# A change to a kernel

A Trainium2 kernel in Tile for eight cores. Each change is traced through the code before it is run; then its result is given, and at the end why.

## The inputs

From the reference program:

~~~python
D_MODEL = 1024
BATCH = 1
SEQ = 256
DEPTH = 1
D_RNN = 1024
RNN_HEADS = 16
RNN_HEAD_DIM = D_RNN // RNN_HEADS
CONV_WIDTH = 4
LRU_C = 8.0
D_SG = 1024
SG_GROUPS = 8
SG_GROUP_DIM = D_SG // SG_GROUPS
SG_CHUNK = 128
N_EXPERTS = 32
TOP_K = 4
D_EXPERT = 1024
SWIGLU_LIMIT = 7.0
SWIGLU_ALPHA = 1.702
MOE_BLOCK = 256
EPS = 1e-6
N_MOD = 6
IN_SPLITS = (D_RNN, 2 * D_RNN, 2 * D_RNN + D_SG, 2 * D_RNN + 2 * D_SG, 2 * D_RNN + 2 * D_SG + D_MODEL)
D_IN = 2 * D_RNN + 2 * D_SG + 2 * D_MODEL
kernel_name = "hybrid_rglru_gmlp_moe_adaln"
_first_inputs = setup_float32
_narrow_inputs = setup_float32
~~~

The reference program's inputs, by name, type and shape, before any split over the cores:

~~~text
x: bfloat16 [1, 256, 1024]
c: bfloat16 [1, 1024]
ada_w: bfloat16 [1, 1024, 6144]
ada_b: bfloat16 [1, 6144]
norm1_g: bfloat16 [1, 1024]
w_in: bfloat16 [1, 1024, 6144]
conv_w: bfloat16 [1, 4, 1024]
conv_b: bfloat16 [1, 1024]
lru_wa: bfloat16 [1, 16, 64, 64]
lru_ba: bfloat16 [1, 1024]
lru_wx: bfloat16 [1, 16, 64, 64]
lru_bx: bfloat16 [1, 1024]
lru_lam: bfloat16 [1, 1024]
sg_ln_g: bfloat16 [1, 1024]
sg_ln_b: bfloat16 [1, 1024]
sg_ws: bfloat16 [1, 8, 128, 128]
sg_bs: bfloat16 [1, 8, 128]
w_br_rnn: bfloat16 [1, 1024, 1024]
w_br_sg: bfloat16 [1, 1024, 1024]
w_out: bfloat16 [1, 1024, 1024]
norm2_g: bfloat16 [1, 1024]
w_router: bfloat16 [1, 1024, 32]
b_router: bfloat16 [1, 32]
w_gu: bfloat16 [1, 32, 1024, 2048]
b_gu: bfloat16 [1, 32, 2048]
w_down: bfloat16 [1, 32, 1024, 1024]
b_down: bfloat16 [1, 32, 1024]
final_g: bfloat16 [1024]
~~~

## The kernel

This version passes the check below.

~~~python
from contextlib import ExitStack
from concourse import mybir, bass
C3 = ("core_a", "core_b", "hbm")
BF = mybir.dt.bfloat16
F32 = mybir.dt.float32
A = mybir.AluOpType
F = mybir.ActivationFunctionType
EPS = 1e-6
G8 = [list(range(8))]
def input_shard_spec():
    last = (None, C3)
    return {
        "c": last, "ada_w": (None, C3, None),
        "conv_w": (None, None, C3), "conv_b": last, "lru_ba": last, "lru_bx": last, "lru_lam": last,
        "sg_ln_g": last, "sg_ln_b": last,
        "lru_wa": (None, C3, None, None), "lru_wx": (None, C3, None, None),
        "sg_ws": (None, C3, None, None), "sg_bs": (None, C3, None),
        "w_br_rnn": (None, None, C3), "w_br_sg": (None, None, C3), "w_out": (None, None, C3),
        "w_router": (None, C3, None),
        "w_gu": (None, C3, None, None), "b_gu": (None, C3, None),
        "w_down": (None, C3, None, None), "b_down": (None, C3, None),
    }
def kernel(tc, ins, outs):
    nc = tc.nc
    V, S, PE, PL, SY = nc.vector, nc.scalar, nc.tensor, nc.gpsimd, nc.sync
    out = outs[0][0]
    def sync_dep(later, earlier):
        tc.add_manual_dep(later.ins, earlier.ins.name,
                          mybir.DependencyInfo(mybir.DependencyClass.Sync, mybir.DependencyReason.DATA),
                          reason="pace the loads")
    issued = []
    def load(dst, src, depth=3):
        d = SY.dma_start(out=dst, in_=src)
        if len(issued) >= depth:
            sync_dep(d, issued[-depth])
        issued.append(d)
        return d
    coll = {}
    def gather(pairs):
        cc = coll["cc"]
        for d, s, pat in pairs:
            sem = cc.sems[coll["n"]]
            coll["n"] += 1
            kind = "rearrange" if pat.startswith("R (S") else "repeat"
            inc = cc.remote_dma_broadcast_einops(d, s, remote_sem=sem, **{kind: pat}, **({"sizes": {"a": 16}} if "a" in pat.replace("R", "") else {}))
            cc.wait_inc(sem, inc, acquire=[d])
    with ExitStack() as es:
        wpool = es.enter_context(tc.sbuf_pool(name="wts", bufs=1))
        kp = es.enter_context(tc.sbuf_pool(name="keep", bufs=1))
        maa = kp.tile([128, 8, 16], F32, name="maa")
        mab = kp.tile([128, 8, 32], F32, name="mab")
        sta = kp.tile([128, 8, 4], F32, name="sta")
        L0a = kp.tile([128, 8, 32], F32, name="L0a")
        plA = kp.tile([128, 8, 66], F32, name="plA")
        R1 = kp.tile([128, 8, 256], BF, name="R1")
        R2 = kp.tile([128, 8, 256], BF, name="R2")
        R3 = kp.tile([128, 8, 256], BF, name="R3")
        coll["cc"] = es.enter_context(tc.collective(replica_groups=G8, sems=12, shared_outs=[t[:] for t in (maa, mab, sta, L0a, plA, R1, R2, R3)]))
        coll["n"] = 0
        pid_sp = SY.partition_id()
        pid_v = V.partition_id()
        identf = kp.tile([128, 128], F32, name="identf")
        ident = kp.tile([128, 128], BF, name="ident")
        upper = kp.tile([128, 128], BF, name="upper")
        onesb = kp.tile([128, 128], BF, name="onesb")
        onesf = kp.tile([128, 128], F32, name="onesf")
        iota1 = kp.tile([128, 128], F32, name="iota1")
        epsc = kp.tile([128, 1], F32, name="epsc")
        tiny = kp.tile([128, 1], F32, name="tiny")
        V.memset(onesf[:], 1.0)
        V.memset(epsc[:], EPS)
        V.memset(tiny[:], 1e-30)
        V.memset(onesb[:], 1.0)
        A2 = kp.tile([128, 8], F32, name="A2")
        own = kp.tile([128, 7], F32, name="own")
        modf = kp.tile([128, 56], F32, name="modf")
        gt2b = kp.tile([128, 1024], BF, name="gt2b")
        bguT = kp.tile([128, 4, 2, 8], F32, name="bguT")
        xres = kp.tile([128, 2, 8, 128], BF, name="xres")
        fgb = kp.tile([128, 256], BF, name="fgb")
        bdn = kp.tile([4, 1024], BF, name="bdn")
        bgr = kp.tile([64, 128], BF, name="bgr")
        brb = kp.tile([128, 32], BF, name="brb")
        ws2 = kp.tile([128, 32], F32, name="ws2")
        gt1h = kp.tile([128, 1], F32, name="gt1h")
        xTo = kp.tile([128, 256], BF, name="xTo")
        wob = kp.tile([128, 8, 128], BF, name="wob")
        msb = kp.tile([128, 256], BF, name="msb")
        L0p = kp.tile([128, 32], F32, name="L0p")
        Sel = kp.tile([128, 2, 32], BF, name="Sel")
        Bq = kp.tile([128, 128], F32, name="Bq")
        wtiles = {}
        def load_expert(e, wpool, n):
            for s in range(4):
                for g in range(2):
                    for kh in range(2):
                        t = wpool.tile([128, 4, 256], BF, name="wgu", tag="wgu", bufs=16 * n)
                        c0 = g * 1024 + s * 256
                        load(t[:], ins["w_gu"][0, e, kh * 512:(kh + 1) * 512, c0:c0 + 256].rearrange("(k p) f -> p k f", p=128), 4)
                        wtiles["gu", e, s, g, kh] = t
            for h in range(2):
                for f in range(4):
                    t = wpool.tile([128, 2, 512], BF, name="wdn", tag="wdn", bufs=8 * n)
                    load(t[:], ins["w_down"][0, e, f * 256:(f + 1) * 256, h * 512:(h + 1) * 512].rearrange("(k p) d -> p k d", p=128), 4)
                    wtiles["dn", e, h, f] = t
        def small(dst, src):
            return SY.dma_start(out=dst, in_=src)
        with tc.sbuf_pool(name="early", bufs=1) as ep, tc.psum_pool(name="ps1", bufs=1) as pp:
            vsa = ep.tile([57, 128], BF, name="vsa")
            vsb = ep.tile([16, 128], BF, name="vsb")
            cT = ep.tile([128, 1], BF, name="cT")
            x = [ep.tile([128, 1024], BF, name=f"x{b}") for b in range(2)]
            xj = ep.tile([128, 2, 128], BF, name="xj")
            adaw = ep.tile([128, 6144], BF, name="adaw")
            win = ep.tile([128, 6, 8, 128], BF, name="win")
            wbr = ep.tile([128, 8, 128], BF, name="wbr")
            wbs = ep.tile([128, 8, 128], BF, name="wbs")
            wsl = ep.tile([128, 128], BF, name="wsl")
            lnb = ep.tile([128, 128], BF, name="lnb")
            bsr = ep.tile([1, 128], BF, name="bsr")
            wabd = ep.tile([128, 128], BF, name="wabd")
            wxbd = ep.tile([128, 128], BF, name="wxbd")
            wrj = ep.tile([128, 32], BF, name="wrj")
            xp = ep.tile([128, 259], F32, name="xp")
            V.memset(xp[:, 0:3], 0.0)
            PL.affine_select(out=identf[:], in_=onesf[:], pattern=[[-1, 128]], compare_op=A.is_equal, fill=0.0, base=0, channel_multiplier=1)
            PL.memset(wabd[:], 0.0)
            PL.memset(wxbd[:], 0.0)
            wv = ins["w_in"][0].rearrange("(k p) c -> p k c", p=128)
            def ada(q):
                load(adaw[:, q * 1024:(q + 1) * 1024], ins["ada_w"][0, :, q * 1024:(q + 1) * 1024])
            def wi(i):
                load(win[:, i], wv[:, :, bass.ds(pid_sp * 128 + i * 1024, 128)])
            small(cT[:], ins["c"].rearrange("o p -> p o"))
            S.dma_start(out=x[0][:], in_=ins["x"][0, 0:128, :])
            S.dma_start(out=x[1][:], in_=ins["x"][0, 128:256, :])
            small(vsa[56:57, :], ins["lru_lam"][:, :])
            small(vsa[0:48, :], ins["ada_b"][0].rearrange("(r c) -> r c", c=128))
            ada(0)
            small(vsa[48:56, :], ins["norm1_g"][0].rearrange("(r c) -> r c", c=128))
            ada(1)
            wi(0)
            small(vsb[8:12, :], ins["conv_w"][0])
            small(vsb[12:13, :], ins["conv_b"][:, :])
            small(vsb[13:14, :], ins["lru_ba"][:, :])
            wi(3)
            small(vsb[14:15, :], ins["lru_bx"][:, :])
            small(vsb[15:16, :], ins["sg_ln_g"][:, :])
            small(vsb[0:8, :], ins["norm2_g"][0].rearrange("(r c) -> r c", c=128))
            wi(1)
            wi(2)
            for h in range(2):
                PL.dma_start(out=wabd[h * 64:(h + 1) * 64, h * 64:(h + 1) * 64], in_=ins["lru_wa"][0, h])
                PL.dma_start(out=wxbd[h * 64:(h + 1) * 64, h * 64:(h + 1) * 64], in_=ins["lru_wx"][0, h])
            PL.dma_start(out=wsl[:], in_=ins["sg_ws"][0, 0])
            PL.dma_start(out=lnb[:], in_=ins["sg_ln_b"][0:1, :].to_broadcast([128, 128]))
            ada(2)
            small(bsr[:], ins["sg_bs"][0])
            ada(3)
            small(wrj[:], ins["w_router"][0])
            ada(4)
            small(brb[:], ins["b_router"][0:1, :].to_broadcast([128, 32]))
            ada(5)
            wi(4)
            wi(5)
            load(wbs[:], ins["w_br_sg"][0].rearrange("(p k) c -> p k c", k=8))
            load(wbr[:], ins["w_br_rnn"][0].rearrange("(p k) c -> p k c", k=8))
            load(wob[:], ins["w_out"][0].rearrange("(p k) c -> p k c", k=8))
            small(bgr[:], ins["b_gu"][0].rearrange("e (f p) -> (e f) p", p=128))
            small(bdn[:], ins["b_down"][0])
            for e in range(2):
                load_expert(e, wpool, 2)
                for q in (2 * e, 2 * e + 1):
                    small(fgb[q * 32:(q + 1) * 32, :], ins["final_g"][q * 256:(q + 1) * 256].unsqueeze(0).to_broadcast([32, 256]))
            ms_ = es.enter_context(ExitStack())
            ms_.enter_context(tc.manual_schedule(engines={mybir.EngineType.PE, mybir.EngineType.Activation, mybir.EngineType.DVE, mybir.EngineType.Pool}))
            EXPLN = "natural_log_exp_and_others"
            S.preload_act_table_set(EXPLN)
            V.tensor_copy(out=ident[:], in_=identf[:])
            PL.affine_select(out=upper[:], in_=onesb[:], pattern=[[1, 128]], compare_op=A.is_gt, fill=0.0, base=0, channel_multiplier=-1)
            PL.memset(xres[:], 0.0)
            PL.iota(iota1[:], pattern=[[1, 128]], base=1, channel_multiplier=0, allow_small_or_imprecise_dtypes=True)
            ss = ep.tile([128, 2], F32, name="ss")
            rs = ep.tile([128, 2], F32, name="rs")
            scr = [ep.tile([128, 1024], BF, name=f"scr{b}") for b in range(2)]
            cth = ep.tile([128, 1], F32, name="cth")
            csil = ep.tile([128, 1], BF, name="csil")
            S.activation(cth[:], cT[:], F.Exp, scale=-1.0)
            V.tensor_scalar(out=cth[:], in0=cth[:], scalar1=1.0, scalar2=None, op0=A.add)
            V.reciprocal(out=cth[:], in_=cth[:])
            V.tensor_tensor(out=csil[:], in0=cth[:], in1=cT[:], op=A.mult)
            S.activation(scr[0][:], x[0][:], F.Square, accum_out=ss[:, 0:1])
            V.scalar_tensor_tensor(out=scr[1][:], in0=x[1][:], scalar=1.0, in1=x[1][:], op0=A.mult, op1=A.mult, accum_out=ss[:, 1:2])
            for b in range(2):
                S.activation(rs[:, b:b + 1], ss[:, b:b + 1], F.Ln, scale=1.0 / 1024, bias=epsc[:])
                S.activation(rs[:, b:b + 1], rs[:, b:b + 1], F.Exp, scale=-0.5)
            xn = [ep.tile([128, 1024], BF, name=f"xn{b}") for b in range(2)]
            for b in range(2):
                V.tensor_scalar(out=xn[b][:], in0=x[b][:], scalar1=rs[:, b:b + 1], scalar2=None, op0=A.mult)
            def mod_part(lo, hi, nm, ma):
                mp = pp.tile([128, hi - lo], F32, name="mp" + nm, tag="sm", bufs=2)
                for r in range(lo, hi):
                    PE.matmul(mp[:, r - lo:r - lo + 1], lhsT=adaw[:, r * 128:(r + 1) * 128], rhs=csil[:], start=True, stop=True)
                ms = ep.tile([128, hi - lo], F32, name="ms" + nm)
                V.tensor_copy(out=ms[:], in_=mp[:])
                gather([(ma[:], ms[:], "R p f -> S p R f")])
            def mod_sum(lo, hi, ma):
                V.tensor_reduce(out=modf[:, lo:hi], in_=ma[:].rearrange("p r c -> p c r"), axis=mybir.AxisListType.X, op=A.add)
                V.tensor_tensor(out=modf[:, lo:hi], in0=modf[:, lo:hi], in1=vT[:, lo:hi], op=A.add)
            mod_part(0, 16, "a", maa)
            hps = [pp.tile([128, 4, 256], BF, name=f"hps{i}", tag=f"hps{i}") for i in range(2)]
            for b in range(2):
                for k in (0, 4, 1, 5, 2, 6, 3, 7):
                    PE.transpose(hps[k // 4][:, k % 4, b * 128:(b + 1) * 128], xn[b][:, k * 128:(k + 1) * 128], ident[:])
            vps = pp.tile([128, 57], BF, name="vps", tag="sm", bufs=2)
            PE.transpose(vps[:], vsa[:], ident[0:57, 0:57])
            vT = ep.tile([128, 57], F32, name="vT")
            V.tensor_copy(out=vT[:], in_=vps[:])
            g1 = vT[:, 48:56]
            lam = vT[:, 56:57]
            sp = ep.tile([128, 8], F32, name="sp")
            S.activation(sp[:, 0:1], lam, F.Abs)
            S.activation(sp[:, 1:2], sp[:, 0:1], F.Exp, scale=-1.0)
            S.activation(sp[:, 2:3], sp[:, 1:2], F.Ln, bias=1.0)
            S.preload_act_table_set("gelu_apprx_tanh_and_others")
            mod_sum(0, 16, maa)
            A1 = ep.tile([128, 8], F32, name="A1")
            V.scalar_tensor_tensor(out=A1[:], in0=modf[:, 8:16], scalar=1.0, in1=g1, op0=A.add, op1=A.mult)
            hT = [ep.tile([128, 4, 256], BF, name=f"hT{i}") for i in range(2)]
            for k in range(4):
                V.tensor_scalar(out=hT[0][:, k], in0=hps[0][:, k], scalar1=A1[:, k:k + 1], scalar2=modf[:, k:k + 1], op0=A.mult, op1=A.add)
                S.activation(hT[1][:, k], hps[1][:, k], F.Identity, scale=A1[:, 4 + k:5 + k], bias=modf[:, 4 + k:5 + k])
            korder = (0, 4, 1, 5, 2, 6, 3, 7)
            def zT(s):
                z = pp.tile([128, 256], F32, name=f"z{s}", tag="z", bufs=4)
                for k in korder:
                    PE.matmul(z[:], lhsT=win[:, s, k], rhs=hT[k // 4][:, k % 4], start=k == 0, stop=k == 7)
                return z
            zx = zT(0)
            V.tensor_copy(out=xp[:, 3:259], in_=zx[:])
            zv = [pp.tile([128, 128], F32, name=f"zv{b}", tag="z", bufs=4) for b in range(2)]
            for b in range(2):
                for k in korder:
                    PE.matmul(zv[b][:], lhsT=hT[k // 4][:, k % 4, b * 128:(b + 1) * 128], rhs=win[:, 3, k], start=k == 0, stop=k == 7)
            vg = ep.tile([128, 2, 128], F32, name="vg")
            vsq = ep.tile([128, 2, 128], F32, name="vsq")
            st = ep.tile([128, 2, 2], F32, name="st")
            for b in range(2):
                S.activation(vg[:, b], zv[b][:], F.Gelu_apprx_tanh, accum_out=st[:, b, 0:1])
            for b in range(2):
                S.activation(vsq[:, b], vg[:, b], F.Square, accum_out=st[:, b, 1:2])
            gather([(sta[:], st[:].rearrange("p b f -> p (b f)"), "R p f -> S p R f")])
            vpb = pp.tile([128, 16], BF, name="vpb", tag="sm", bufs=2)
            PE.transpose(vpb[:], vsb[:], ident[0:16, 0:16])
            vTb = ep.tile([128, 16], F32, name="vTb")
            V.tensor_copy(out=vTb[:], in_=vpb[:])
            g2 = vTb[:, 0:8]
            cw = lambda i: vTb[:, 8 + i:9 + i]
            cb, lba, lbx, lng = (vTb[:, 12 + i:13 + i] for i in range(4))
            lap = ep.tile([128, 4], F32, name="lap")
            ee = sp[:, 1:2]
            xc = ep.tile([128, 256], F32, name="xc")
            xcb = ep.tile([128, 256], BF, name="xcb")
            V.tensor_scalar(out=xc[:], in0=xp[:, 3:259], scalar1=cw(3), scalar2=cb, op0=A.mult, op1=A.add)
            V.tensor_scalar(out=sp[:, 3:4], in0=ee, scalar1=-0.25, scalar2=1.0 / 3, op0=A.mult, op1=A.add)
            V.scalar_tensor_tensor(out=xc[:], in0=xp[:, 0:256], scalar=cw(0), in1=xc[:], op0=A.mult, op1=A.add)
            V.tensor_scalar(out=sp[:, 3:4], in0=sp[:, 3:4], scalar1=ee, scalar2=-0.5, op0=A.mult, op1=A.add)
            V.tensor_scalar(out=lap[:, 1:2], in0=lba, scalar1=0.5, scalar2=None, op0=A.mult)
            V.scalar_tensor_tensor(out=xc[:], in0=xp[:, 1:257], scalar=cw(1), in1=xc[:], op0=A.mult, op1=A.add)
            V.tensor_scalar(out=sp[:, 3:4], in0=sp[:, 3:4], scalar1=ee, scalar2=1.0, op0=A.mult, op1=A.add)
            V.tensor_scalar(out=lap[:, 2:3], in0=lbx, scalar1=0.5, scalar2=None, op0=A.mult)
            V.scalar_tensor_tensor(out=xc[:], in0=xp[:, 2:258], scalar=cw(2), in1=xc[:], op0=A.mult, op1=A.add)
            V.tensor_scalar(out=sp[:, 3:4], in0=sp[:, 3:4], scalar1=ee, scalar2=None, op0=A.mult)
            V.tensor_scalar(out=sp[:, 4:5], in0=ee, scalar1=1.0 / 64, scalar2=None, op0=A.is_lt)
            V.tensor_copy(out=xcb[:], in_=xc[:])
            V.tensor_scalar(out=sp[:, 5:6], in0=lam, scalar1=-1.0, scalar2=0.0, op0=A.mult, op1=A.max)
            V.tensor_tensor(out=sp[:, 3:4], in0=sp[:, 3:4], in1=sp[:, 2:3], op=A.subtract)
            V.scalar_tensor_tensor(out=sp[:, 3:4], in0=sp[:, 3:4], scalar=sp[:, 4:5], in1=sp[:, 2:3], op0=A.mult, op1=A.add)
            V.tensor_tensor(out=sp[:, 5:6], in0=sp[:, 5:6], in1=sp[:, 3:4], op=A.add)
            V.tensor_scalar(out=lap[:, 0:1], in0=sp[:, 5:6], scalar1=2.0, scalar2=None, op0=A.mult)
            V.tensor_scalar(out=lap[:, 3:4], in0=sp[:, 5:6], scalar1=-4.0, scalar2=None, op0=A.mult)
            zg = zT(1)
            pr = pp.tile([128, 256], F32, name="pr", tag="z", bufs=4)
            pi = pp.tile([128, 256], F32, name="pi", tag="z", bufs=4)
            PE.matmul(pr[:], lhsT=wabd[:], rhs=xcb[:], start=True, stop=True)
            PE.matmul(pi[:], lhsT=wxbd[:], rhs=xcb[:], start=True, stop=True)
            zu = zT(2)
            thr = ep.tile([128, 256], F32, name="thr")
            thi = ep.tile([128, 256], F32, name="thi")
            tt = ep.tile([128, 256], F32, name="tt")
            gg = ep.tile([128, 256], F32, name="gg")
            gu = ep.tile([128, 256], F32, name="gu")
            S.activation(gg[:], zg[:], F.Gelu_apprx_tanh)
            S.activation(thr[:], pr[:], F.Tanh, scale=0.5, bias=lap[:, 1:2])
            S.activation(thi[:], pi[:], F.Tanh, scale=0.5, bias=lap[:, 2:3])
            S.activation(tt[:], thr[:], F.Tanh, scale=lap[:, 0:1], bias=lap[:, 0:1])
            S.activation(gu[:], zu[:], F.Gelu_apprx_tanh)
            V.scalar_tensor_tensor(out=thi[:], in0=thi[:], scalar=1.0, in1=xc[:], op0=A.add, op1=A.mult)
            S.preload_act_table_set(EXPLN)
            wsm = ep.tile([128, 128], BF, name="wsm")
            PL.affine_select(out=wsm[:], in_=wsl[:], pattern=[[-1, 128]], compare_op=A.is_ge, fill=0.0, base=0, channel_multiplier=1)
            wtp = pp.tile([128, 128], BF, name="wtp", tag="sm", bufs=2)
            PE.transpose(wtp[:], wsm[:], ident[:])
            wT = ep.tile([128, 128], BF, name="wT")
            V.tensor_copy(out=wT[:], in_=wtp[:])
            o2p = pp.tile([128, 128], F32, name="o2p", tag="sm", bufs=2)
            PE.matmul(o2p[:], lhsT=lnb[:], rhs=wT[:], start=True, stop=False)
            PE.matmul(o2p[:], lhsT=onesb[0:1, :], rhs=bsr[:], start=False, stop=True)
            o2 = ep.tile([128, 128], F32, name="o2")
            V.tensor_copy(out=o2[:], in_=o2p[:])
            sm = ep.tile([128, 4], F32, name="smv")
            V.tensor_reduce(out=sm[:], in_=sta[:].rearrange("p r c -> p c r"), axis=mybir.AxisListType.X, op=A.add)
            V.tensor_scalar(out=sm[:], in0=sm[:], scalar1=1.0 / 1024, scalar2=None, op0=A.mult)
            smv = sm[:].rearrange("p (b f) -> p b f", f=2)
            var = ep.tile([128, 2], F32, name="var")
            V.tensor_tensor(out=var[:], in0=smv[:, :, 0], in1=smv[:, :, 0], op=A.mult)
            V.tensor_tensor(out=var[:], in0=smv[:, :, 1], in1=var[:], op=A.subtract)
            V.tensor_scalar(out=var[:], in0=var[:], scalar1=0.0, scalar2=None, op0=A.max)
            lt = ep.tile([128, 256], F32, name="lt")
            l1t = ep.tile([128, 256], F32, name="l1t")
            tq = ep.tile([128, 256], F32, name="tq")
            av = ep.tile([128, 256], F32, name="av")
            S.activation(lt[:], tt[:], F.Ln, bias=tiny[:])
            S.activation(l1t[:], tt[:], F.Ln, bias=1.0)
            S.activation(var[:], var[:], F.Ln, bias=epsc[:])
            S.activation(var[:], var[:], F.Exp, scale=-0.5)
            S.activation(av[:], thr[:], F.Exp, scale=lap[:, 3:4], bias=lap[:, 3:4])
            V.scalar_tensor_tensor(out=tq[:], in0=lt[:], scalar=0.5, in1=l1t[:], op0=A.mult, op1=A.subtract)
            S.activation(tq[:], tq[:], F.Exp)
            S.preload_act_table_set("exp_and_others")
            vn = ep.tile([128, 2, 128], BF, name="vn")
            for b in range(2):
                V.tensor_scalar(out=vn[:, b], in0=vg[:, b], scalar1=sm[:, 2 * b:2 * b + 1], scalar2=var[:, b:b + 1], op0=A.subtract, op1=A.mult)
            svp = pp.tile([128, 2, 128], F32, name="svp", tag="z", bufs=4)
            ys = ep.tile([128, 256], BF, name="ys")
            yst = ep.tile([128, 2, 128], F32, name="yst")
            for b in range(2):
                PE.matmul(svp[:, b], lhsT=vn[:, b], rhs=wT[:], start=True, stop=True)
            V.tensor_tensor(out=thi[:], in0=thi[:], in1=tq[:], op=A.mult)
            for b in range(2):
                V.scalar_tensor_tensor(out=yst[:, b], in0=svp[:, b], scalar=lng, in1=o2[:], op0=A.mult, op1=A.add)
            V.tensor_tensor(out=ys[:], in0=yst[:].rearrange("p b t -> p (b t)"), in1=gu[:], op=A.mult)
            Yr, Ys = R2, R1
            gather([(Ys[:], ys[:], "R (a b) t -> S (R a) b t")])
            hs = ep.tile([128, 256], F32, name="hs")
            V.tensor_tensor_scan(out=hs[:], data0=av[:], data1=thi[:], initial=0.0, op0=A.mult, op1=A.add)
            yr = ep.tile([128, 256], BF, name="yr")
            V.tensor_tensor(out=yr[:], in0=hs[:], in1=gg[:], op=A.mult)
            gather([(Yr[:], yr[:], "R (a b) t -> S (R a) b t")])
            zr = zT(4)
            tg1 = ep.tile([128, 256], F32, name="tg1")
            zs = zT(5)
            tg2 = ep.tile([128, 256], F32, name="tg2")
            S.activation(tg2[:], zs[:], F.Tanh, scale=0.5)
            S.activation(tg1[:], zr[:], F.Tanh, scale=0.5)
            S.preload_act_table_set(EXPLN)
            mod_part(16, 48, "b", mab)
            for b in range(2):
                V.tensor_copy(out=xj[:, b], in_=x[b][:, bass.ds(pid_v * 128, 128)])
            xtp = pp.tile([128, 2, 128], BF, name="xtp", tag="sm", bufs=2)
            for b in range(2):
                PE.transpose(xtp[:, b], xj[:, b], ident[:])
            V.tensor_copy(out=xTo[:], in_=xtp[:].rearrange("p b t -> p (b t)"))
            V.tensor_copy(out=modf[:, 48:56], in_=g2)
            wrf = ep.tile([128, 32], F32, name="wrf")
            V.tensor_copy(out=wrf[:], in_=wrj[:])
            bgp = pp.tile([128, 64], BF, name="bgp", tag="sm", bufs=2)
            PE.transpose(bgp[:], bgr[:], ident[0:64, 0:64])
            V.tensor_copy(out=bguT[:].rearrange("p e g f -> p (e g f)"), in_=bgp[:])
            V.tensor_scalar(out=bguT[:, :, 1, :], in0=bguT[:, :, 1, :], scalar1=1.0, scalar2=None, op0=A.add)
            V.memset(Sel[:], 0.0)
            for b in range(2):
                with nc.allow_low_precision("zeros and ones"):
                    V.tensor_reduce(out=Sel[:, b, b * 16:(b + 1) * 16], in_=identf[:].rearrange("p (r a) -> p a r", a=16), axis=mybir.AxisListType.X, op=A.add)
            for q in range(4):
                V.tensor_reduce(out=Bq[:, q * 32:(q + 1) * 32], in_=identf[:].rearrange("p (q m) -> p m q", m=32), axis=mybir.AxisListType.X, op=A.add)
            p1 = pp.tile([128, 256], F32, name="p1", tag="z", bufs=4)
            p2 = pp.tile([128, 256], F32, name="p2", tag="z", bufs=4)
            for k in range(8):
                PE.matmul(p2[:], lhsT=wbs[:, k], rhs=Ys[:, k], start=k == 0, stop=k == 7)
            for k in range(8):
                PE.matmul(p1[:], lhsT=wbr[:, k], rhs=Yr[:, k], start=k == 0, stop=k == 7)
            m1 = ep.tile([128, 256], F32, name="m1")
            m2 = ep.tile([128, 256], F32, name="m2")
            V.scalar_tensor_tensor(out=m2[:], in0=tg2[:], scalar=1.0, in1=p2[:], op0=A.add, op1=A.mult)
            V.scalar_tensor_tensor(out=m1[:], in0=tg1[:], scalar=1.0, in1=p1[:], op0=A.add, op1=A.mult)
            V.tensor_tensor(out=msb[:], in0=m1[:], in1=m2[:], op=A.add)
            gather([(R3[:], msb[:], "R (a b) t -> S (R a) b t")])
            mod_sum(16, 48, mab)
            V.tensor_copy(out=own[:], in_=modf[:].rearrange("p (s k) -> p s k", k=8)[:, :, bass.ds(pid_v, 1)].rearrange("p s k -> p (s k)"))
            V.scalar_tensor_tensor(out=A2[:], in0=modf[:, 32:40], scalar=1.0, in1=g2, op0=A.add, op1=A.mult)
            B2 = modf[:, 24:32]
            V.tensor_scalar(out=gt1h[:], in0=own[:, 2:3], scalar1=0.5, scalar2=None, op0=A.mult)
            A2o = ep.tile([128, 1], F32, name="A2o")
            V.scalar_tensor_tensor(out=A2o[:], in0=own[:, 4:5], scalar=1.0, in1=own[:, 6:7], op0=A.add, op1=A.mult)
            shb = ep.tile([128, 128], F32, name="shb")
            V.tensor_scalar(out=shb[:], in0=onesf[:], scalar1=own[:, 3:4], scalar2=None, op0=A.mult)
            V.tensor_scalar(out=ws2[:], in0=wrj[:], scalar1=A2o[:], scalar2=None, op0=A.mult)
            l0ps = pp.tile([128, 32], F32, name="l0ps", tag="sm", bufs=2)
            PE.matmul(l0ps[:], lhsT=shb[:], rhs=wrf[:], start=True, stop=True)
            V.tensor_copy(out=L0p[:], in_=l0ps[:])
            gather([(L0a[:], L0p[:], "R p f -> S p R f")])
            for i in range(2):
                gp = pp.tile([128, 512], F32, name="gp", tag="z", bufs=4)
                for k in range(4):
                    dg = ep.tile([128, 128], F32, name="dg", tag="dg", bufs=4)
                    V.tensor_scalar(out=dg[:], in0=identf[:], scalar1=modf[:, 40 + 4 * i + k:41 + 4 * i + k], scalar2=None, op0=A.mult)
                    PE.matmul(gp[:, k * 128:(k + 1) * 128], lhsT=onesf[:], rhs=dg[:], start=True, stop=True)
                S.copy(gt2b[:, i * 512:(i + 1) * 512], gp[:])
            V.tensor_tensor(out=bdn[:], in0=bdn[:], in1=gt2b[0:4, :], op=A.mult)
        with tc.sbuf_pool(name="wts2", bufs=1, reuse_waits="tile") as wpool2, tc.sbuf_pool(name="late", bufs=1, reuse_waits="tile") as lp, \
                tc.psum_pool(name="ps2", bufs=1, reuse_waits="tile") as pp:
            load_expert(2, wpool2, 1)
            load_expert(3, wpool, 2)
            def bank(tag, dt=F32):
                return pp.tile([128, 512 if dt == F32 else 1024], dt, name=tag, tag=tag, bufs=2)
            xh = lp.tile([128, 2, 8, 128], BF, name="xh", tag="xh")
            P1 = {}
            PTw = lp.tile([128, 4, 2, 128], BF, name="PTw")
            wjT = lp.tile([4, 2, 128], BF, name="wjT")
            Y = [[pp.tile([128, 512], F32, name=f"Y{b}{h}") for h in range(2)] for b in range(2)]
            mx = bank("gup")
            for k in range(8):
                PE.matmul(mx[:, 0:256], lhsT=wob[:, k], rhs=R3[:, k], start=k == 0, stop=k == 7)
            x1t = lp.tile([128, 2, 8, 16], F32, name="x1T", tag="th", bufs=2)
            x1T = [x1t[:, b] for b in range(2)]
            for b in range(2):
                V.scalar_tensor_tensor(out=x1T[b].rearrange("d s a -> d a s"), in0=mx[:, b * 128:(b + 1) * 128].rearrange("d (a s) -> d a s", s=8),
                                       scalar=gt1h[:], in1=xTo[:, b * 128:(b + 1) * 128].rearrange("d (a s) -> d a s", s=8), op0=A.mult, op1=A.add)
            pl = lp.tile([128, 2, 33], F32, name="pl")
            x1o = lp.tile([128, 2, 128], BF, name="x1o")
            sq = lp.tile([128, 128], F32, name="sq", tag="th", bufs=2)
            xpp = [bank("big"), bank("big")]
            for b in range(2):
                xv = x1T[b].rearrange("d s a -> d (s a)")
                PE.transpose(xpp[b][:, 0:128], xv, identf[:])
                PE.matmul(xpp[b][:, 128:160], lhsT=xv, rhs=ws2[:], start=True, stop=True)
            for b in range(2):
                S.activation(sq[:], xpp[b][:, 0:128], F.Square, accum_out=pl[:, b, 32:33])
                V.tensor_copy(out=pl[:, b, 0:32], in_=xpp[b][:, 128:160])
            for b in range(2):
                V.tensor_copy(out=x1o[:, b], in_=xpp[b][:, 0:128])
            x1A = R1[:].rearrange("p r (b d) -> p r b d", b=2)
            gather([(plA[:], pl[:].rearrange("p b f -> p (b f)"), "R p f -> S p R f"),
                    (R1[:], x1o[:].rearrange("p b d -> p (b d)"), "R p f -> S p R f")])
            V.tensor_copy(out=xres[:, :, bass.ds(pid_v, 1), :], in_=x1o[:].unsqueeze(2))
            xrf = xres[:].rearrange("p b r d -> p b (r d)")
            for b in range(2):
                for h in range(2):
                    PE.matmul(Y[b][h][:], lhsT=ident[:], rhs=xrf[:, b, h * 512:(h + 1) * 512], start=True, stop=False)
            L0 = lp.tile([128, 32], F32, name="L0")
            V.tensor_reduce(out=L0[:], in_=L0a[:].rearrange("p r c -> p c r"), axis=mybir.AxisListType.X, op=A.add)
            V.tensor_tensor(out=L0[:], in0=L0[:], in1=brb[:], op=A.add)
            Ls = lp.tile([128, 2, 33], F32, name="Ls")
            pv = plA[:].rearrange("p r (b f) -> p b f r", b=2)
            ls2 = lp.tile([128, 2], F32, name="ls2")
            V.tensor_reduce(out=ls2[:], in_=pv[:, :, 32], axis=mybir.AxisListType.X, op=A.add)
            for b in range(2):
                V.tensor_reduce(out=Ls[:, b, 0:32], in_=pv[:, b, 0:32], axis=mybir.AxisListType.X, op=A.add)
            rs2 = lp.tile([128, 2], F32, name="rs2")
            S.activation(rs2[:], ls2[:], F.Ln, scale=1.0 / 1024, bias=epsc[:])
            S.activation(rs2[:], rs2[:], F.Exp, scale=-0.5)
            lg = lp.tile([128, 2, 32], F32, name="lg")
            t8 = lp.tile([128, 2, 8], F32, name="t8")
            nv1 = lp.tile([128, 2], F32, name="nv1")
            ex = lp.tile([128, 2, 32], F32, name="ex")
            mk = lp.tile([128, 2, 32], BF, name="mk")
            sw = lp.tile([128, 2], F32, name="sw")
            for b in range(2):
                V.scalar_tensor_tensor(out=lg[:, b], in0=Ls[:, b, 0:32], scalar=rs2[:, b:b + 1], in1=L0[:], op0=A.mult, op1=A.add)
            for b in range(2):
                V.max(out=t8[:, b], in_=lg[:, b])
            for b in range(2):
                V.tensor_scalar(out=mk[:, b], in0=lg[:, b], scalar1=t8[:, b, 3:4], scalar2=None, op0=A.is_ge)
            mj = lp.tile([128, 2, 4], BF, name="mj")
            wj = lp.tile([128, 2, 4], F32, name="wj")
            V.tensor_copy(out=mj[:], in_=mk[:, :, bass.ds(pid_v * 4, 4)])
            pos = bank("gup")
            posv = pos[:, 0:8].rearrange("p (b e) -> p b e", b=2)
            PE.matmul(posv[:, 0], lhsT=upper[:], rhs=mj[:, 0], start=True, stop=True)
            PE.matmul(posv[:, 1], lhsT=upper[:], rhs=mj[:, 1], start=True, stop=False)
            PE.matmul(posv[:, 1], lhsT=onesb[:], rhs=mj[:, 0], start=False, stop=True)
            for b in range(2):
                PE.matmul(pos[:, 8:12], lhsT=onesb[:], rhs=mj[:, b], start=b == 0, stop=b == 1)
            V.tensor_scalar(out=nv1[:], in0=t8[:, :, 0], scalar1=-1.0, scalar2=None, op0=A.mult)
            for b in range(2):
                S.activation(ex[:, b], lg[:, b], F.Exp, bias=nv1[:, b:b + 1])
            S.preload_act_table_set("exp_and_others")
            for b in range(2):
                V.tensor_scalar(out=xh[:, b], in0=x1A[:, :, b, :], scalar1=rs2[:, b:b + 1], scalar2=None, op0=A.mult)
            posm = lp.tile([128, 2, 4], F32, name="posm")
            V.scalar_tensor_tensor(out=posm[:], in0=posv, scalar=1.0, in1=mj[:], op0=A.add, op1=A.mult)
            cnt = lp.tile([1, 4], mybir.dt.int32, name="cnt")
            V.tensor_scalar(out=cnt[:], in0=pos[0:1, 8:12], scalar1=1.0, scalar2=128.0, op0=A.max, op1=A.min)
            shp = []
            def p1_of(e):
                P1[e] = lp.tile([128, 2, 128], BF, name="P1", tag="P1", bufs=2)
                for b in range(2):
                    V.tensor_scalar(out=P1[e][:, b], in0=iota1[:], scalar1=posm[:, b, e:e + 1], scalar2=None, op0=A.is_equal)
            xgs = {}
            last_tanh = None
            def gather_tokens(e):
                xg = [lp.tile([128, 4, 128], BF, name=f"xg{i}", tag=f"xg{i}", bufs=2) for i in range(2)]
                for i in range(2):
                    xps = bank("big")
                    for k in range(4):
                        for b in range(2):
                            PE.matmul(xps[:, k * 128:(k + 1) * 128], lhsT=xh[:, b, 4 * i + k], rhs=P1[e][:, b], start=b == 0, stop=b == 1)
                    for k in range(4):
                        kk = 4 * i + k
                        if i:
                            S.activation(xg[i][:, k], xps[:, k * 128:(k + 1) * 128], F.Identity, scale=A2[:, kk:kk + 1], bias=B2[:, kk:kk + 1])
                        else:
                            V.tensor_scalar(out=xg[i][:, k], in0=xps[:, k * 128:(k + 1) * 128], scalar1=A2[:, kk:kk + 1], scalar2=B2[:, kk:kk + 1], op0=A.mult, op1=A.add)
                xgs[e] = xg
            def gu_step(e, s, act):
                xg = xgs[e]
                gp = gup[s % 2][:].rearrange("p (g j t) -> p g j t", g=2, j=2)
                for g in range(2):
                    for j in range(2):
                        for k in range(8):
                            PE.matmul(gp[:, g, j].shape_from_register(shp[e]), lhsT=wtiles["gu", e, s, g, k // 4][:, k % 4, j * 128:(j + 1) * 128], rhs=xg[k // 4][:, k % 4].shape_from_register(shp[e]), start=k == 0, stop=k == 7)
                gs = lp.tile([128, 2, 2, 128], F32, name="gs", tag="gs", bufs=2)
                for g in range(2):
                    for j in range(2):
                        V.tensor_scalar(out=gs[:, g, j], in0=gp[:, g, j], scalar1=bguT[:, e, g, 2 * s + j:2 * s + j + 1], scalar2=7.0 + g, op0=A.add, op1=A.min)
                th = lp.tile([128, 2, 128], F32, name="th", tag="th", bufs=2)
                nonlocal last_tanh
                last_tanh = S.activation(th[:], gs[:, 0], F.Tanh, scale=0.851)
                V.scalar_tensor_tensor(out=th[:], in0=th[:], scalar=1.0, in1=gs[:, 0], op0=A.add, op1=A.mult)
                V.scalar_tensor_tensor(out=act[s][:], in0=gs[:, 1], scalar=-6.0, in1=th[:], op0=A.max, op1=A.mult)
            def scatter(e, h, ye):
                for b in range(2):
                    PE.matmul(Y[b][h][:], lhsT=PTw[:, e, b], rhs=ye[h][:], start=False, stop=e == 3)
            p1_of(0)
            gather_tokens(0)
            gup = []
            for i in range(2):
                gup.append(bank("gup"))
                V.memset(gup[i][:], 0.0)
            for e in range(4):
                n_e = nc.values_load(cnt[0:1, e:e + 1], engines=[mybir.EngineType.PE], min_val=1, max_val=128, skip_runtime_bounds_check_because="clamped to 1..128 above")
                shp.append(PE.shape_register(e))
                PE.move_shape([shp[e]], [[(1, n_e)]])
            for b in range(2):
                V.scalar_tensor_tensor(out=ex[:, b], in0=lg[:, b], scalar=t8[:, b, 3:4], in1=ex[:, b], op0=A.is_ge, op1=A.mult, accum_out=sw[:, b:b + 1])
            V.reciprocal(out=sw[:], in_=sw[:])
            V.tensor_copy(out=wj[:], in_=ex[:, :, bass.ds(pid_v * 4, 4)])
            wjb = lp.tile([128, 2, 4], F32, name="wjb")
            for b in range(2):
                V.tensor_scalar(out=wjb[:, b], in0=wj[:, b], scalar1=sw[:, b:b + 1], scalar2=None, op0=A.mult)
            wjh = lp.tile([128, 2, 4], F32, name="wjh")
            V.tensor_scalar(out=wjh[:], in0=wjb[:], scalar1=0.5, scalar2=None, op0=A.mult)
            ms_.close()
            Pw = lp.tile([128, 2, 4, 128], BF, name="Pw", tag="pw")
            yes = {}
            for e in range(4):
                act = [lp.tile([128, 2, 128], BF, name=f"act{s}", tag=f"act{s}", bufs=2) for s in range(4)]
                gu_step(e, 0, act)
                if e:
                    for h in range(2):
                        scatter(e - 1, h, yes[e - 1])
                if e < 3:
                    p1_of(e + 1)
                gu_step(e, 1, act)
                gu_step(e, 2, act)
                if e < 3:
                    gather_tokens(e + 1)
                gu_step(e, 3, act)
                if e == 0:
                    for i in range(4):
                        for b in range(2):
                            V.tensor_scalar(out=Pw[:, b, i], in0=iota1[:], scalar1=posm[:, b, i:i + 1], scalar2=wjh[:, b, i:i + 1], op0=A.is_equal, op1=A.mult)
                dp = [bank("big"), bank("big")]
                ye = [lp.tile([128, 512], BF, name=f"ye{h}", tag=f"ye{h}", bufs=2) for h in range(2)]
                yes[e] = ye
                def down(h, f0, f1):
                    for f in range(f0, f1):
                        PE.matmul(dp[h][:], lhsT=act[f // 2][:, f % 2], rhs=wtiles["dn", e, h, f // 2][:, f % 2], start=f == 0, stop=f == 7)
                    if f1 == 8:
                        V.tensor_tensor(out=ye[h][:], in0=dp[h][:], in1=gt2b[:, h * 512:(h + 1) * 512], op=A.mult)
                if e < 3:
                    for h in range(2):
                        down(h, 0, 6)
                    for h in range(2):
                        down(h, 6, 8)
                if e == 0:
                    for i in range(4):
                        tp = bank("big", BF)
                        for b in range(2):
                            PE.transpose(tp[:, b * 128:(b + 1) * 128], Pw[:, b, i], ident[:])
                        S.copy(PTw[:, i], tp[:, 0:256].rearrange("p (b t) -> p b t", b=2))
                    wtp2 = bank("big")
                    for b in range(2):
                        PE.transpose(wtp2[0:4, b * 128:(b + 1) * 128], wjb[:, b], identf[:])
                    V.tensor_copy(out=wjT[:], in_=wtp2[0:4, 0:256].rearrange("p (b t) -> p b t", b=2))
                    for b in range(2):
                        for h in range(2):
                            PE.matmul(Y[b][h][:], lhsT=wjT[:, b], rhs=bdn[:, h * 512:(h + 1) * 512], start=False, stop=False)
                if e == 3:
                    pre = S.preload_act_table_set(EXPLN)
                    tc.add_manual_dep(pre.ins, last_tanh.ins.name, mybir.DependencyInfo(mybir.DependencyClass.NoSync, mybir.DependencyReason.DATA), reason="table")
                    ysb = lp.tile([128, 2, 2, 512], BF, name="ysb", tag="xh")
                    for h in range(2):
                        down(h, 0, 8)
                        scatter(3, h, ye)
                        V.tensor_copy(out=ysb[:, h, 0], in_=Y[0][h][:])
                        S.copy(ysb[:, h, 1], Y[1][h][:])
                        rv = R2[:, 4 * h:4 * h + 4].rearrange("p x y -> p (x y)")
                        gather([(rv, ysb[:, h].rearrange("p b d -> p (b d)"), "R (S a) f -> S (R a) f")])
            fin = bank("big")
            for q in range(4):
                for b in range(2):
                    PE.matmul(fin[q * 32:(q + 1) * 32, 0:256], lhsT=Sel[:, b], rhs=R2[:, 4 * (q // 2) + 2 * b + q % 2], start=b == 0, stop=b == 1, tile_position=(0, q * 32))
            fss = lp.tile([128, 2], F32, name="fss")
            fsq = lp.tile([128, 256], F32, name="fsq", tag="th", bufs=2)
            S.activation(fsq[:], fin[:, 0:256], F.Square, scale=1.0 / 32, accum_out=fss[:, 0:1])
            frp = bank("big")
            PE.matmul(frp[:, 0:1], lhsT=Bq[:], rhs=fss[:, 0:1], start=True, stop=True)
            S.activation(fss[:, 1:2], frp[:, 0:1], F.Ln, bias=epsc[:])
            S.activation(fss[:, 1:2], fss[:, 1:2], F.Exp, scale=-0.5)
            fo = lp.tile([128, 256], BF, name="fo")
            V.scalar_tensor_tensor(out=fo[:], in0=fin[:, 0:256], scalar=fss[:, 1:2], in1=fgb[:], op0=A.mult, op1=A.mult)
            gather([(R3[:], fo[:], "R p f -> S p R f")])
            ov = out.rearrange("(m r) (q c) -> q m r c", r=8, q=4)
            for q in range(4):
                (SY if q % 2 else S).dma_start(out=ov[q], in_=R3[q * 32:(q + 1) * 32])
~~~

## The check

Each version is built for the chip and then run in the instruction-level simulator with its race detector on. The run must end, and the outputs must be finite and agree with the reference within bounds. A version can fail by a data race, a semaphore race, a deadlock, NaN or inf, wrong values, a read of memory that it has not written, or a refusal by the build. The simulator fills memory that was never written with NaN and refuses most reads of bytes that still belong to an earlier tile. Tile gives a tile its slot at its first write; tiles of one tag take their slots in the order in which the code first writes them, while other ready work may be reordered; a deadlock over slots is found when the kernel is built.

## Change 1, to the kernel above

~~~diff
--- before.py
+++ after.py
@@ -55,7 +55,7 @@
         R1 = kp.tile([128, 8, 256], BF, name="R1")
         R2 = kp.tile([128, 8, 256], BF, name="R2")
         R3 = kp.tile([128, 8, 256], BF, name="R3")
-        coll["cc"] = es.enter_context(tc.collective(replica_groups=G8, sems=12, shared_outs=[t[:] for t in (maa, mab, sta, L0a, plA, R1, R2, R3)]))
+        coll["cc"] = es.enter_context(tc.collective(replica_groups=G8, sems=13, shared_outs=[t[:] for t in (maa, mab, sta, L0a, plA, R1, R2, R3)]))
         coll["n"] = 0
         pid_sp = SY.partition_id()
         pid_v = V.partition_id()
@@ -90,6 +90,11 @@
         Sel = kp.tile([128, 2, 32], BF, name="Sel")
         Bq = kp.tile([128, 128], F32, name="Bq")
         wtiles = {}
+        BLOCKS = ((0, 512), (512, 256), (768, 256))
+        def last_down(c0, n, f):
+            if n == 512:
+                return wtiles["dn", 3, c0 // 512, f // 2][:, f % 2]
+            return wtiles["dn", 3, 1, (c0 - 512) // 256 * 2 + f // 4][:].rearrange("p k d -> p (k d)")[:, f % 4 * 256:f % 4 * 256 + 256]
         def load_expert(e, wpool, n):
             for s in range(4):
                 for g in range(2):
@@ -101,7 +106,10 @@
             for h in range(2):
                 for f in range(4):
                     t = wpool.tile([128, 2, 512], BF, name="wdn", tag="wdn", bufs=8 * n)
-                    load(t[:], ins["w_down"][0, e, f * 256:(f + 1) * 256, h * 512:(h + 1) * 512].rearrange("(k p) d -> p k d", p=128), 4)
+                    if e == 3 and h == 1:
+                        load(t[:].rearrange("p k (a d) -> p (k a) d", a=2), ins["w_down"][0, e, f % 2 * 512:f % 2 * 512 + 512, 512 + f // 2 * 256:768 + f // 2 * 256].rearrange("(k p) d -> p k d", p=128), 4)
+                    else:
+                        load(t[:], ins["w_down"][0, e, f * 256:(f + 1) * 256, h * 512:(h + 1) * 512].rearrange("(k p) d -> p k d", p=128), 4)
                     wtiles["dn", e, h, f] = t
         def small(dst, src):
             return SY.dma_start(out=dst, in_=src)
@@ -491,6 +499,9 @@
             posm = lp.tile([128, 2, 4], F32, name="posm")
             V.scalar_tensor_tensor(out=posm[:], in0=posv, scalar=1.0, in1=mj[:], op0=A.add, op1=A.mult)
             cnt = lp.tile([1, 4], mybir.dt.int32, name="cnt")
+            cnf = lp.tile([1, 4], F32, name="cnf")
+            mxf = lp.tile([1, 1], F32, name="mxf")
+            V.tensor_copy(out=cnf[:], in_=pos[0:1, 8:12])
             V.tensor_scalar(out=cnt[:], in0=pos[0:1, 8:12], scalar1=1.0, scalar2=128.0, op0=A.max, op1=A.min)
             shp = []
             def p1_of(e):
@@ -553,8 +564,62 @@
             V.tensor_scalar(out=wjh[:], in0=wjb[:], scalar1=0.5, scalar2=None, op0=A.mult)
             ms_.close()
             Pw = lp.tile([128, 2, 4, 128], BF, name="Pw", tag="pw")
+            CAP = 128
+            poso = lp.tile([128, 2, 4], F32, name="poso")
+            mxc = lp.tile([1, 1], mybir.dt.int32, name="mxc")
+            V.tensor_scalar(out=poso[:], in0=posm[:], scalar1=-float(CAP), scalar2=None, op0=A.add)
+            V.tensor_reduce(out=mxf[:], in_=cnf[:], axis=mybir.AxisListType.X, op=A.max)
+            V.tensor_copy(out=mxc[:], in_=mxf[:])
+            def overflow():
+                most = nc.values_load(mxc[0:1, 0:1], min_val=0, max_val=256, skip_runtime_bounds_check_because="a count of 256 tokens")
+                wbf = xres[:].rearrange("p b r d -> p (b r d)").rearrange("p (k c) -> p k c", k=8)
+                xa = R1[:].rearrange("p x y -> p (x y)").rearrange("p (i k t) -> p i k t", i=2, k=8)
+                xg, act = xa[:, 0], xa[:, 1]
+                gt = plA[:].rearrange("p r f -> p (r f)")[:, 0:384].rearrange("p (g t) -> p g t", g=3)
+                gs, th = gt[:, 0:2], gt[:, 2]
+                P1o, Pwo, PTo = (R3[:, i].rearrange("p (b t) -> p b t", b=2) for i in range(3))
+                yeo = R3[:, 3]
+                with tc.If(most > CAP):
+                    for e in range(4):
+                        for b in range(2):
+                            V.tensor_scalar(out=P1o[:, b], in0=iota1[:], scalar1=poso[:, b, e:e + 1], scalar2=None, op0=A.is_equal)
+                            V.tensor_scalar(out=Pwo[:, b], in0=iota1[:], scalar1=poso[:, b, e:e + 1], scalar2=wjh[:, b, e:e + 1], op0=A.is_equal, op1=A.mult)
+                        for i in range(2):
+                            xps = bank("big")
+                            for k in range(4):
+                                for b in range(2):
+                                    PE.matmul(xps[:, k * 128:(k + 1) * 128], lhsT=xh[:, b, 4 * i + k], rhs=P1o[:, b], start=b == 0, stop=b == 1)
+                            for k in range(4):
+                                kk = 4 * i + k
+                                V.tensor_scalar(out=xg[:, kk], in0=xps[:, k * 128:(k + 1) * 128], scalar1=A2[:, kk:kk + 1], scalar2=B2[:, kk:kk + 1], op0=A.mult, op1=A.add)
+                        tpo = bank("big", BF)
+                        for b in range(2):
+                            PE.transpose(tpo[:, b * 128:(b + 1) * 128], Pwo[:, b], ident[:])
+                        V.tensor_copy(out=PTo[:], in_=tpo[:, 0:256].rearrange("p (b t) -> p b t", b=2))
+                        for s in range(8):
+                            for g in range(2):
+                                PL.dma_start(out=wbf[:, :, g * 128:(g + 1) * 128], in_=ins["w_gu"][0, e, :, g * 1024 + s * 128:g * 1024 + s * 128 + 128].rearrange("(k p) f -> p k f", p=128))
+                            gp = bank("big")
+                            for g in range(2):
+                                for k in range(8):
+                                    PE.matmul(gp[:, g * 128:(g + 1) * 128], lhsT=wbf[:, k, g * 128:(g + 1) * 128], rhs=xg[:, k], start=k == 0, stop=k == 7)
+                            for g in range(2):
+                                V.tensor_scalar(out=gs[:, g], in0=gp[:, g * 128:(g + 1) * 128], scalar1=bguT[:, e, g, s:s + 1], scalar2=7.0 + g, op0=A.add, op1=A.min)
+                            S.activation(th, gs[:, 0], F.Tanh, scale=0.851)
+                            V.scalar_tensor_tensor(out=th, in0=th, scalar=1.0, in1=gs[:, 0], op0=A.add, op1=A.mult)
+                            V.scalar_tensor_tensor(out=act[:, s], in0=gs[:, 1], scalar=-6.0, in1=th, op0=A.max, op1=A.mult)
+                        for c in range(4):
+                            PL.dma_start(out=wbf, in_=ins["w_down"][0, e, :, c * 256:(c + 1) * 256].rearrange("(k p) d -> p k d", p=128))
+                            dpo = bank("big")
+                            for f in range(8):
+                                PE.matmul(dpo[:, 0:256], lhsT=act[:, f], rhs=wbf[:, f], start=f == 0, stop=f == 7)
+                            V.tensor_tensor(out=yeo, in0=dpo[:, 0:256], in1=gt2b[:, c * 256:(c + 1) * 256], op=A.mult)
+                            for b in range(2):
+                                PE.matmul(Y[b][c // 2][:, c % 2 * 256:c % 2 * 256 + 256], lhsT=PTo[:, b], rhs=yeo, start=False, stop=False)
             yes = {}
             for e in range(4):
+                if e == 3:
+                    overflow()
                 act = [lp.tile([128, 2, 128], BF, name=f"act{s}", tag=f"act{s}", bufs=2) for s in range(4)]
                 gu_step(e, 0, act)
                 if e:
@@ -600,18 +665,32 @@
                 if e == 3:
                     pre = S.preload_act_table_set(EXPLN)
                     tc.add_manual_dep(pre.ins, last_tanh.ins.name, mybir.DependencyInfo(mybir.DependencyClass.NoSync, mybir.DependencyReason.DATA), reason="table")
-                    ysb = lp.tile([128, 2, 2, 512], BF, name="ysb", tag="xh")
-                    for h in range(2):
-                        down(h, 0, 8)
-                        scatter(3, h, ye)
-                        V.tensor_copy(out=ysb[:, h, 0], in_=Y[0][h][:])
-                        S.copy(ysb[:, h, 1], Y[1][h][:])
-                        rv = R2[:, 4 * h:4 * h + 4].rearrange("p x y -> p (x y)")
-                        gather([(rv, ysb[:, h].rearrange("p b d -> p (b d)"), "R (S a) f -> S (R a) f")])
+                    ysb = lp.tile([128, 2048], BF, name="ysb", tag="xh")
+                    yc = lp.tile([128, 2, 256], BF, name="yc", tag="gs", bufs=2)
+                    with tc.manual_schedule(engines={mybir.EngineType.PE, mybir.EngineType.DVE, mybir.EngineType.Activation, mybir.EngineType.Pool}):
+                        for c0, n in BLOCKS:
+                            h, o = c0 // 512, c0 % 512
+                            for f in range(8):
+                                PE.matmul(dp[h][:, o:o + n], lhsT=act[f // 2][:, f % 2], rhs=last_down(c0, n, f), start=f == 0, stop=f == 7)
+                            V.tensor_tensor(out=ye[h][:, o:o + n], in0=dp[h][:, o:o + n], in1=gt2b[:, c0:c0 + n], op=A.mult)
+                            Yc = [Y[b][h][:, o:o + n] for b in range(2)]
+                            if c0 == 768:
+                                Yc = [gup[b][:, 0:n] for b in range(2)]
+                            for b in range(2):
+                                PE.matmul(Yc[b], lhsT=PTw[:, e, b], rhs=ye[h][:, o:o + n], start=False, stop=True)
+                            V.tensor_copy(out=ysb[:, 2 * c0:2 * c0 + n], in_=Yc[0])
+                            S.copy(ysb[:, 2 * c0 + n:2 * c0 + 2 * n], Yc[1])
+                            if c0 == 512:
+                                V.tensor_copy(out=yc[:, 0], in_=Y[0][1][:, 256:512])
+                                S.copy(yc[:, 1], Y[1][1][:, 256:512])
+                                for b in range(2):
+                                    PE.matmul(gup[b][:, 0:n], lhsT=ident[:], rhs=yc[:, b], start=True, stop=False)
+                            rv = R2[:].rearrange("p x y -> p (x y)")[:, 2 * c0:2 * c0 + 2 * n]
+                            gather([(rv, ysb[:, 2 * c0:2 * c0 + 2 * n], "R (S a) f -> S (R a) f")])
             fin = bank("big")
             for q in range(4):
                 for b in range(2):
-                    PE.matmul(fin[q * 32:(q + 1) * 32, 0:256], lhsT=Sel[:, b], rhs=R2[:, 4 * (q // 2) + 2 * b + q % 2], start=b == 0, stop=b == 1, tile_position=(0, q * 32))
+                    PE.matmul(fin[q * 32:(q + 1) * 32, 0:256], lhsT=Sel[:, b], rhs=R2[:, 2 * q + b if q > 1 else 2 * b + q], start=b == 0, stop=b == 1, tile_position=(0, q * 32))
             fss = lp.tile([128, 2], F32, name="fss")
             fsq = lp.tile([128, 256], F32, name="fsq", tag="th", bufs=2)
             S.activation(fsq[:], fin[:, 0:256], F.Square, scale=1.0 / 32, accum_out=fss[:, 0:1])
~~~

### Trace

1. Hunks in order.
 - `sems=13`: collective semaphores.
 - `BLOCKS`, `last_down`: indices into expert 3's "wdn" tiles.
 - `load_expert`: new layout for e=3, h=1.
 - `cnf`, `mxf`: small tiles; a new DVE read of `pos` (tag "gup").
 - `poso`, `mxc`, `overflow()`: a conditional that uses xres, R1, R3, plA as scratch, "big" banks, and adds into Y.
 - `overflow()` called at e == 3.
 - The e == 3 tail: three blocks, `ysb` reshaped (tag "xh"), `yc` (tag "gs"), `gup` reused, three gathers into R2, a manual schedule.
 - `fin`: R2 row index.

2. Semaphores. Gathers in order: maa 0, sta 1, Ys 2, Yr 3, mab 4, R3 5, L0a 6, plA 7, R1 8, blocks 9, 10, 11, final R3 12. That is 13 semaphores, each used once, matching `sems=13`. No wait can be met by another gather's increment.

3. Weight layout. For e=3, h=1 tile f takes rows `f % 2 * 512` onward and columns `512 + f // 2 * 256` onward: f=0 rows 0–511, columns 512–767; f=1 rows 512–1023, same columns; f=2, 3 columns 768–1023. Source is [128,4,256]; destination "p (k a) d" has (k a) stepping 256 uniformly, also [128,4,256]. `last_down(512, 256, 5)` picks tile 1, chunk 1: rows 512+128 = 640 = 5·128. `last_down(768, 256, 7)` picks tile 3, chunk 3: row 896. `last_down(0, 512, f)` uses the unchanged h=0 layout. `down` is no longer called for e=3, so no reader expects the old h=1 layout.

4. Count path. `cnf` reads `pos[0:1, 8:12]`, written by the two ones-matmuls, before `gup[0]` and `gup[1]` are created. "gup" order is mx, pos, gup[0], gup[1]; gup[1] takes pos's slot and its memset follows the cnf copy on DVE. `mxf` and `mxc` are written by V before `values_load`. The count is unclamped, up to 256, exact in F32.

5. Overflow shapes. xres holds 2·8·128 = 2048 elements = 8·256 for `wbf`. R1 holds 2048 = 2·8·128 for xg and act. plA has 528 floats; 384 are used as [3,128]. R3 rows 0–3 of 256 hold P1o, Pwo, PTo, yeo. Each is written inside the conditional before its read; xg fills kk 0..7, act s 0..7, and each `wbf` half is loaded per s. `bguT[:, e, g, s]` with s 0..7 matches `2 * s + j`. `poso` = posm−128, so rank 129 matches iota 1 and unchosen tokens (−128) match nothing. Operands: DVE ops have at most one PSUM input, Pool touches only DRAM and SBUF by DMA, and matmuls write 256 columns or fewer.

6. Do the scratch buffers lose live data? xres is last read by the Y identity matmuls; R1 by the `xh` build; plA by the Ls and ls2 reductions; R3 by `mx`. All precede e == 3 and Tile tracks each. xh is still live, and `ysb` (tag "xh") is first written after the conditional.

7. Can another core's DMA land in this scratch? R1 and plA receive nothing after gathers 8 and 7, already waited on. R3 receives the final `fo`. A sender's `fo` needs `fin`, which reads all R2 rows, including this core's blocks. Those follow V and S reads of Y and gup, which follow the overflow matmuls: yeo and PTo feed Y, and the P1o and Pwo reads come earlier in that data chain. The Trainium skill's tensor engine page says matmuls start and complete in program order, so this core's R3 reads end before its blocks go out. Ordered.

8. Overflow accumulation. Y was opened with `start=True` over all 512 columns, so its bits are set; overflow uses `start=False`. Expert 3 is included, its main contribution coming later. Do the conditional's "big" tiles block anything? Earlier big tiles (dp of e=2, xps of e=3) have readers already written, and dp of e=3 is first written afterwards. xg tiles for e=3 use other tags. Expert 3's loads wait on expert 0's slots, not on the conditional. No cycle.

9. Tail, block (0,512): dp[0] is computed with start at f=0, multiplied into ye[0], scattered to Y[b][0]; ysb 0:512 is b0 and 512:1024 is b1. Block (512,256): dp[1][:, 0:256], Y[b][1][:, 0:256], ysb 1024:1280 and 1280:1536. Block (768,256): dp[1][:, 256:512]; its start clears bits over the whole bank, but columns 0:256 are finished and their data is kept. ysb 1536:2048.

10. Does the last block lose its earlier sum by going to gup? `yc` copies Y[b][1][:, 256:512], holding residual, bias, experts 0–2 and overflow; the scatter of expert 2 precedes it. The identity matmul `start=True, stop=False` puts it in gup[b][:, 0:256] and sets its bits. The Trainium skill's PSUM page prescribes exactly such a matmul for a nonzero seed. The scatter then adds with `start=False`. Between them PE writes only dp[1], another bank, so gup's bits survive. The read of Y is synchronised, and that page says that hardware allows such a read even in mid-group. The extra cost is one bf16 rounding of a partial sum, the size of the rounding `ysb` already has.

11. Slots and banks. gup[0] and gup[1] were last read by V for s=2 and s=3 of expert 3, before act feeds dp. `yc` is 1024 bytes in a 2048-byte "gs" slot, following gs(3,3), so it takes gs(3,2)'s slot, whose readers came earlier. V and S read different banks: Y[0] against Y[1], gup[0] against gup[1]. PE's return to dp[1] in block 768 shares a bank with V's earlier read; Tile's bank tracker orders the pair.

12. Manual order: do the three gathers stall each other? Every core sends block i before needing others' block i, and no send depends on a remote receipt of a later block. A core in overflow delays the rest only. The table preload is tied to `last_tanh`, which comes after the conditional's Tanh.

13. `fin`. Flat R2: block 0 rows 0,1 = b0, rows 2,3 = b1, so `2 * b + q` for q 0,1. Block 512 is rows 4,5 and block 768 rows 6,7, so `2 * q + b` gives 4+b and 6+b. Pattern "R (S a) f" has f = 1024, 512, 512 on both sides.

14. Space, in bytes per partition. wts 98304, keep 32936, wts2 49152, late about 30744: 211136. New tiles: cnf 16, mxf 4, poso 32, mxc 4, at most 128 with padding: about 211264 before the padding of the other tiles, against about 208 KiB. PSUM stays at 2+2+4 = 8 banks.

15. Weighing. The riskiest new access is R3 as local scratch under a remote destination; it closes because `fo` needs every R2 row, sent only after the overflow matmuls. The next is gup seeded through `ident[:]` with `start=True, stop=False`. Residual risk lies in how the builder handles a conditional around tiles and DMAs. No fault was found, so a pass is forecast.

Verdict before the run: it passes the check (chance of passing: 78 in 100).

### Result

The version passed the check.

## Why change 1 passed

A near version deadlocked:

~~~text
concourse.bass_interp.DeadlockException: Deadlock detected!
Tile xg0_1681 (needed by I-1674, BassTileConditionalBlock from kernel.py::576) is waiting for a slot of tag 'xg0' (without tag= or offset=, a tile's tag is its name) of pool 'late' (bufs=2); only 1 of that tag's slots is held (by xg0_1576), but this control-flow block can't start until as many are free as its body uses.
If the tiles on a line above must be live at the same time, raise bufs= for their tag or give some of them another tag.
Core 0, ins I-2928, InstTensorScalarPtr from kernel.py::537 deadlocked waiting for instruction I-2832, InstTensorScalarPtr from kernel.py::607 to start in instruction I-2928
[cut]
~~~

From that version to this one (the hunks that bear on the fault; 2 others are left out):

~~~diff
--- before.py
+++ after.py
@@ -574,12 +574,15 @@
                 most = nc.values_load(mxc[0:1, 0:1], min_val=0, max_val=256, skip_runtime_bounds_check_because="a count of 256 tokens")
                 wbf = xres[:].rearrange("p b r d -> p (b r d)").rearrange("p (k c) -> p k c", k=8)
+                xa = R1[:].rearrange("p x y -> p (x y)").rearrange("p (i k t) -> p i k t", i=2, k=8)
+                xg, act = xa[:, 0], xa[:, 1]
+                gt = plA[:].rearrange("p r f -> p (r f)")[:, 0:384].rearrange("p (g t) -> p g t", g=3)
+                gs, th = gt[:, 0:2], gt[:, 2]
+                P1o, Pwo, PTo = (R3[:, i].rearrange("p (b t) -> p b t", b=2) for i in range(3))
+                yeo = R3[:, 3]
                 with tc.If(most > CAP):
                     for e in range(4):
-                        P1o = lp.tile([128, 2, 128], BF, name="P1", tag="P1", bufs=2)
-                        Pwo = lp.tile([128, 2, 128], BF, name="P1", tag="P1", bufs=2)
                         for b in range(2):
                             V.tensor_scalar(out=P1o[:, b], in0=iota1[:], scalar1=poso[:, b, e:e + 1], scalar2=None, op0=A.is_equal)
                             V.tensor_scalar(out=Pwo[:, b], in0=iota1[:], scalar1=poso[:, b, e:e + 1], scalar2=wjh[:, b, e:e + 1], op0=A.is_equal, op1=A.mult)
-                        xg = [lp.tile([128, 4, 128], BF, name=f"xg{i}", tag=f"xg{i}", bufs=2) for i in range(2)]
                         for i in range(2):
                             xps = bank("big")
@@ -589,11 +592,9 @@
                             for k in range(4):
                                 kk = 4 * i + k
-                                V.tensor_scalar(out=xg[i][:, k], in0=xps[:, k * 128:(k + 1) * 128], scalar1=A2[:, kk:kk + 1], scalar2=B2[:, kk:kk + 1], op0=A.mult, op1=A.add)
+                                V.tensor_scalar(out=xg[:, kk], in0=xps[:, k * 128:(k + 1) * 128], scalar1=A2[:, kk:kk + 1], scalar2=B2[:, kk:kk + 1], op0=A.mult, op1=A.add)
                         tpo = bank("big", BF)
-                        PTo = lp.tile([128, 2, 128], BF, name="PTo")
                         for b in range(2):
                             PE.transpose(tpo[:, b * 128:(b + 1) * 128], Pwo[:, b], ident[:])
                         V.tensor_copy(out=PTo[:], in_=tpo[:, 0:256].rearrange("p (b t) -> p b t", b=2))
-                        act = [lp.tile([128, 2, 128], BF, name=f"act{i}", tag=f"act{i}", bufs=2) for i in range(4)]
                         for s in range(8):
                             for g in range(2):
@@ -602,21 +603,18 @@
                             for g in range(2):
                                 for k in range(8):
-                                    PE.matmul(gp[:, g * 128:(g + 1) * 128], lhsT=wbf[:, k, g * 128:(g + 1) * 128], rhs=xg[k // 4][:, k % 4], start=k == 0, stop=k == 7)
-                            gs = lp.tile([128, 2, 2, 128], F32, name="gs", tag="gs", bufs=2)
+                                    PE.matmul(gp[:, g * 128:(g + 1) * 128], lhsT=wbf[:, k, g * 128:(g + 1) * 128], rhs=xg[:, k], start=k == 0, stop=k == 7)
                             for g in range(2):
-                                V.tensor_scalar(out=gs[:, g, 0], in0=gp[:, g * 128:(g + 1) * 128], scalar1=bguT[:, e, g, s:s + 1], scalar2=7.0 + g, op0=A.add, op1=A.min)
-                            th = lp.tile([128, 2, 128], F32, name="th", tag="th", bufs=2)
-                            S.activation(th[:, 0], gs[:, 0, 0], F.Tanh, scale=0.851)
-                            V.scalar_tensor_tensor(out=th[:, 0], in0=th[:, 0], scalar=1.0, in1=gs[:, 0, 0], op0=A.add, op1=A.mult)
-                            V.scalar_tensor_tensor(out=act[s // 2][:, s % 2], in0=gs[:, 1, 0], scalar=-6.0, in1=th[:, 0], op0=A.max, op1=A.mult)
-                        ye = lp.tile([128, 512], BF, name="ye0", tag="ye0", bufs=2)
+                                V.tensor_scalar(out=gs[:, g], in0=gp[:, g * 128:(g + 1) * 128], scalar1=bguT[:, e, g, s:s + 1], scalar2=7.0 + g, op0=A.add, op1=A.min)
+                            S.activation(th, gs[:, 0], F.Tanh, scale=0.851)
+                            V.scalar_tensor_tensor(out=th, in0=th, scalar=1.0, in1=gs[:, 0], op0=A.add, op1=A.mult)
+                            V.scalar_tensor_tensor(out=act[:, s], in0=gs[:, 1], scalar=-6.0, in1=th, op0=A.max, op1=A.mult)
                         for c in range(4):
                             PL.dma_start(out=wbf, in_=ins["w_down"][0, e, :, c * 256:(c + 1) * 256].rearrange("(k p) d -> p k d", p=128))
                             dpo = bank("big")
                             for f in range(8):
-                                PE.matmul(dpo[:, 0:256], lhsT=act[f // 2][:, f % 2], rhs=wbf[:, f], start=f == 0, stop=f == 7)
-                            V.tensor_tensor(out=ye[:, 0:256], in0=dpo[:, 0:256], in1=gt2b[:, c * 256:(c + 1) * 256], op=A.mult)
+                                PE.matmul(dpo[:, 0:256], lhsT=act[:, f], rhs=wbf[:, f], start=f == 0, stop=f == 7)
+                            V.tensor_tensor(out=yeo, in0=dpo[:, 0:256], in1=gt2b[:, c * 256:(c + 1) * 256], op=A.mult)
                             for b in range(2):
-                                PE.matmul(Y[b][c // 2][:, c % 2 * 256:c % 2 * 256 + 256], lhsT=PTo[:, b], rhs=ye[:, 0:256], start=False, stop=False)
+                                PE.matmul(Y[b][c // 2][:, c % 2 * 256:c % 2 * 256 + 256], lhsT=PTo[:, b], rhs=yeo, start=False, stop=False)
             yes = {}
             for e in range(4):
~~~

The riskiest place is the conditional in `overflow()`, placed just before expert 3. The message states the rule: a control-flow block cannot start until as many slots of a tag are free as its body uses. The near version's body allocated `xg0` tiles from pool 'late' (bufs=2). One slot was still held, by xg0_1576, likely expert 3's gathered tokens, since `gather_tokens(e + 1)` runs in the e = 2 trip, before `overflow()`, and their last reads, in `gu_step(3, …)`, come only after the block: the message has line 537, in `gu_step`, waiting for line 607, in the block, to start. The block therefore waited for a release that comes only after it: a cycle.

The passing version takes this scratch from buffers already written and finished with: `xg, act = xa[:, 0], xa[:, 1]` in R1, `gs, th` in plA, and `P1o, Pwo, PTo` and `yeo` in R3. Only "big" is still allocated inside. Its two slots can all become free: the e = 2 `dp` and the e = 3 `xps` have readers that do not need the block, and expert 3's `dp` comes later.

R3 is also the destination of the last gather, but a peer's `fo` needs all rows of R2, and this core's blocks depend on Y after the overflow matmuls. Two further hunks differ between the versions; they are not printed.

On a chip. No chip run of this version is shown, and a pass in the simulator leaves that open.

The trace in hindsight. The forecast was right. Step 8 asked the deciding question, whether the block's tiles could wait on slots, and answered it correctly for "big" and the xg tags; it did not state the whole-block slot rule that the message gives. Step 7 closed the R3 reuse. Step 11's claims about the `gup` readers and the slot of `yc` hold against the code. Step 14's sum rests on padding that is not printed. The pass settles the doubt in step 15 about the conditional at build; whether the arm was taken in the run is not shown.

To carry over. When a conditional that allocates pool tiles is added, count for each tag that its body allocates from the slots held by tiles that the body does not use and that are read after the block; if too few can come free before it starts, the build deadlocks. Scratch moved into older buffers then needs its last local reader and any remote writer checked.
